# A change to a kernel

A Trainium2 kernel in Tile. Each change is traced through the code before it is run; then its result is given, and at the end why.

## The inputs

From the reference program:

~~~python
D_MODEL = 1024
BATCH = 1
SEQ = 512
DEPTH = 1
D_RNN = 1344
RNN_BLOCKS = 16
RNN_BLOCK_W = D_RNN // RNN_BLOCKS
RNN_CONV_W = 4
LRU_C = 8.0
N_HEADS = 16
N_KV = 4
HEAD_DIM = 64
GROUP = N_HEADS // N_KV
CMP_LEN = 32
CMP_STRIDE = 16
CMP_HIDDEN = 128
SEL_LEN = 64
N_SELECT = 16
WINDOW = 512
Q_BLOCK = 64
D_FF = 3 * D_MODEL
FFN_CONV_W = 3
EPS = 1e-6
NEG = -1e30
FORCE = 1e6
kernel_name = 'hybrid_rglru_nsa_convffn'
_drawn_inputs = setup_inputs
def setup_inputs(seed: int = 0) -> dict:
    key = jax.random.key(seed)
    k = jax.random.split(key, 28)
    def nrm(kk, shape, scale):
        return jax.random.normal(kk, shape, jnp.float32) * scale
    d, hd = D_MODEL, HEAD_DIM
    n_in = 2 * D_RNN + N_HEADS * hd + 6 * N_KV * hd + 3 * N_HEADS + 2 * d
    u = jax.random.uniform(k[9], (D_RNN,), jnp.float32, 0.9, 0.999)
    sg = u ** (1.0 / LRU_C)
    lam = jnp.log(sg) - jnp.log1p(-sg)
    return {
        'x': nrm(k[0], (BATCH, SEQ, d), 1.0),
        'norm1_g': 1.0 + nrm(k[1], (d,), 0.02),
        'w_in': nrm(k[2], (d, n_in), d ** -0.5),
        'rnn_conv_w': nrm(k[3], (RNN_CONV_W, D_RNN), RNN_CONV_W ** -0.5),
        'rnn_conv_b': nrm(k[4], (D_RNN,), 0.02),
        'rg_w_a': nrm(k[5], (RNN_BLOCKS, RNN_BLOCK_W, RNN_BLOCK_W), RNN_BLOCK_W ** -0.5),
        'rg_b_a': nrm(k[6], (D_RNN,), 0.02),
        'rg_w_x': nrm(k[7], (RNN_BLOCKS, RNN_BLOCK_W, RNN_BLOCK_W), RNN_BLOCK_W ** -0.5),
        'rg_b_x': nrm(k[8], (D_RNN,), 0.02),
        'lru_lambda': lam,
        'w_rnn_out': nrm(k[10], (D_RNN, d), D_RNN ** -0.5),
        'q_norm_g': 1.0 + nrm(k[11], (hd,), 0.02),
        'k_cmp_norm_g': 1.0 + nrm(k[12], (hd,), 0.02),
        'k_slc_norm_g': 1.0 + nrm(k[13], (hd,), 0.02),
        'k_win_norm_g': 1.0 + nrm(k[14], (hd,), 0.02),
        'cmp_pe_k': nrm(k[15], (CMP_LEN, hd), 0.1),
        'cmp_w1_k': nrm(k[16], (CMP_LEN * hd, CMP_HIDDEN), (CMP_LEN * hd) ** -0.5),
        'cmp_w2_k': nrm(k[17], (CMP_HIDDEN, hd), CMP_HIDDEN ** -0.5),
        'cmp_pe_v': nrm(k[18], (CMP_LEN, hd), 0.1),
        'cmp_w1_v': nrm(k[19], (CMP_LEN * hd, CMP_HIDDEN), (CMP_LEN * hd) ** -0.5),
        'cmp_w2_v': nrm(k[20], (CMP_HIDDEN, hd), CMP_HIDDEN ** -0.5),
        'w_attn_out': nrm(k[21], (N_HEADS * hd, d), (N_HEADS * hd) ** -0.5),
        'w_out': nrm(k[22], (d, d), d ** -0.5),
        'norm2_g': 1.0 + nrm(k[23], (d,), 0.02),
        'w_up': nrm(k[24], (d, 2 * D_FF), d ** -0.5),
        'ffn_conv_w': nrm(k[25], (FFN_CONV_W, 2 * D_FF), FFN_CONV_W ** -0.5),
        'ffn_conv_b': nrm(k[26], (2 * D_FF,), 0.02),
        'w_down': nrm(k[27], (D_FF, d), D_FF ** -0.5),
    }
def setup_inputs(seed=0):
    import zlib
    import numpy as np
    out = dict(_drawn_inputs(seed))
    spreads = {}
    factors = {'norm1_g': 6.662,
     'rg_b_a': 24.75,
     'rg_b_x': 8.0,
     'q_norm_g': 8.0,
     'k_cmp_norm_g': 50.155,
     'k_slc_norm_g': 8.0,
     'k_win_norm_g': 8.0,
     'cmp_pe_k': 8.0,
     'cmp_pe_v': 27.536,
     'norm2_g': 15.532,
     'ffn_conv_b': 15.375,
     'rnn_conv_b': 3.635}
    for name, (base, spread) in spreads.items():
        noise = np.random.default_rng([zlib.crc32(name.encode()), seed]).standard_normal(out[name].shape)
        drawn = base * np.exp(spread * noise) if base else spread * noise
        out[name] = jnp.asarray(drawn.astype(out[name].dtype))
    for name, factor in factors.items():
        out[name] = (out[name] * factor).astype(out[name].dtype)
    return out
~~~

## The kernel

This version passes the check below. Parts that the changes do not touch are left out, as marked.

~~~python
from contextlib import ExitStack
import numpy as np
import concourse.bass as bass
import concourse.tile as tile
from concourse import mybir
F32 = mybir.dt.float32
F32R = mybir.dt.float32r
I32 = mybir.dt.int32
AF = mybir.ActivationFunctionType
ALU = mybir.AluOpType
AX = mybir.AxisListType
PSUM = bass.MemoryType.PSUM
S = 512
D = 1024
D_RNN = 1344
D_FF = 3072
CH = 126
NCH = 11
NEG = -8e30
EPS = 1e-6
KO = D // 128
FC = D_FF // 128
P_G1, P_G2, P_KS, P_KW, P_KC, P_QG = 0, 8, 16, 17, 18, 19
P_CW, P_CB, P_BA, P_BX, P_LAM = 20, 64, 75, 86, 97
P_FW, P_FB = 108, 252
NP_ = 300
C_ID, C_ONE, C_MASK, C_CM, C_C01, C_BO, C_RM = 0, 128, 256, 768, 896, 1024, 1026
NC_ = 1030
MGR_IN = 8
FILLS = [("q", 2), ("q", 3), ("qn", 1), ("mga", 0), ("mga", 1), ("k", 1), ("kf", 2), ("q", 4), ("q", 5), ("qn", 2),
         ("v", 1), ("mga", 2), ("q", 6), ("mga", 3), ("kf", 3), ("q", 7), ("qn", 3)]
FILLS += [("mga", c) for c in range(4, 8)] + [("mgr", c) for c in range(MGR_IN)]
# ... lines 33 to 39 stand in the diff
RT_L = 10
RES = 0
# ... lines 42 to 57 stand in the diff
             ("rgate", 0), ("rx", 5), ("rgate", 1), ("rgate", 2), ("rgate", 3), ("rx", 6), ("gelu", 0),
             ("rg", 2), ("rx", 7), ("rx", 8), ("rg", 3), ("scan", 1),
             ("rx", 9), ("rgate", 4), ("rgate", 5), ("rx", 10), ("rgate", 6), ("rgate", 7), ("gelu", 1),
             ("rg", 4), ("rg", 5), ("scan", 2), ("rgate", 8), ("rgate", 9), ("rgate", 10), ("gelu", 2)]
def weight_plan():
    p = [("kc", 0, 1024), ("kc", 1, 1024), ("vc", 0, 1024), ("vc", 1, 1024)]
    p += [("ks", 0, 1024), ("kw", 0, 1024), ("w1k", 0, 1024), ("w1k", 1, 1024), ("q", 0, 1024)]
    p += [("w1v", 0, 1024), ("w1v", 1, 1024), ("q", 1, 1024), ("w2", 0, 192)]
    p += [("v0", 0, 912), ("v0", 1, 912), ("v0", 2, 608)]
    for k, c in FILLS:
        if k == "k":
            p += [("ks", c, 1024), ("kw", c, 1024)]
        elif k == "v":
            p += [("v1", 0, 1024), ("v1", 1, 1024)]
        elif k in ("q", "mga", "mgr"):
            p.append((k, c, 1024))
    p += [("ao", c, 1024) for c in range(8)]
    p += [(k, c, 256 if (k, c) == ("rg", 5) else 1024) for k, c in RNN_STEPS if k not in ("scan", "gelu")]
    for m in range(8):
        p += [("mgr", m, 1024)] * (m >= MGR_IN) + [("ro", 2 * m, 768), ("ro", 2 * m + 1, 640)]
    p += [("wo", c, 1024) for c in range(8)]
    for j in range(FC):
        p += [("up", j, 1024), ("up", FC + j, 1024)]
    p += [("dn", c, 1024) for c in range(24)]
    return p
PLAN = weight_plan()
WIDX = {(n, c): i for i, (n, c, _) in enumerate(PLAN)}
def drain(g):
    while True:
        try:
            next(g)
        except StopIteration as e:
            return e.value
class Kern:
    def __init__(self, tc, nc, a, out, dbg=None):
# ... lines 93 to 98 stand in the diff
        raw = (rp or self.wp).tile([128, 1024], F32, name="wraw", bufs=1 if rp else 2)
        hi = self.wp.tile([128, 1024], F32R, name="whi", bufs=3)
        lo = self.wp.tile([128, 1024], F32R, name="wlo", bufs=3)
        return raw, hi, lo
    def _wprep(self, i, rp=None, pri=WPRI):
        nc = self.nc
        name, c, n = PLAN[i]
        raw, hi, lo = self.wtiles(rp)
        nc.sync.dma_start(raw[:, :n], self.a["w"][i, :, :n])
# ... lines 108 to 113 stand in the diff
        while self.wpos <= min(i + ahead, len(PLAN) - 1):
            self._wprep(self.wpos)
            self.wpos += 1
        return self.wready.pop((name, c))
    def mm3(self, ps, wt, cols, rhs, first, last):
        nc = self.nc
        wh, wl = wt
        xh, xl = rhs
        nc.tensor.matmul(ps, wh[:, cols], xh, start=first, stop=False)
        nc.tensor.matmul(ps, wh[:, cols], xl, start=False, stop=False)
        nc.tensor.matmul(ps, wl[:, cols], xh, start=False, stop=last)
    def proj_g(self, name, c):
        wt = self.w(name, c)
        ps = self.mmps()
        for k in range(KO):
            self.mm3(ps, wt, slice(128 * k, 128 * k + 128), (self.xh[:, k], self.xl[:, k]), k == 0, k == KO - 1)
            yield
        return ps
    def mmps(self):
        if self.early is None:
            return self.ps.tile([128, S], F32, name="mm", bufs=self.mmb)
        tag = EARLY[self.early]
        self.early += 1
        return self.ps.tile([128, S], F32, name="em", tag={"m": "mm", "S": "S"}[tag], bufs={"m": 2, "S": 3}[tag])
    def proj(self, name, c):
        return drain(self.proj_g(name, c))
    def split(self, hi, lo, src):
        self.nc.scalar.copy(hi, src)
        self.nc.vector.tensor_sub(lo, src, hi.bitcast(F32))
    def rsqrt(self, y, m, t):
        v = self.nc.vector
        v.tensor_scalar(y.bitcast(I32), m.bitcast(I32), -0.5, 1597463007.0, op0=ALU.mult, op1=ALU.add)
        v.tensor_mul(t, y, y)
        v.tensor_mul(t, t, m)
        v.scalar_tensor_tensor(t, t, -10.0 / 3, t, ALU.add, ALU.mult)
        v.scalar_tensor_tensor(y, t, 5.0, y, ALU.add, ALU.mult)
# ... lines 150 to 157 left out
    def norm_sq(self, k, x, pool):
# ... lines 159 to 166 left out
        if k == KO - 1:
            self.sqs = [pool.tile([128, S], F32R, name=n) for n in ("sqh", "sql")]
            self.split(*self.sqs, self.sqa)
    def norm_sum(self, msp):
        for n, sq in enumerate(self.sqs):
# ... lines 172 to 178 left out
    def build(self):
        tc, nc, a = self.tc, self.nc, self.a
        tp = lambda name, **kw: tc.tile_pool(name=name, bufs=1, reuse_waits="tile", **kw)
        L = ExitStack()
        with L:
            self.cst = L.enter_context(tp("cst"))
            self.wp = L.enter_context(tp("wp"))
            xp = L.enter_context(tp("xp"))
# ... lines 187 to 190 left out
                    self.mg[n, c] = drp.tile([128, S], F32, name=f"{n}{c}")
            self.pp = self.cst.tile([128, NP_], F32, name="pp")
            self.cc = self.cst.tile([128, NC_], F32, name="cc")
            self.ones = self.cst.tile([128, 128], F32R, name="ones")
            self.rstd = self.cst.tile([128, S], F32, name="rstd")
            self.rstdt = self.cst.tile([128, 4], F32, name="rstdt")
            nc.scalar.dma_start(self.pp, a["pp"])
            self.ident = self.cc[:, C_ID:C_ID + 128]
            self.xh = xp.tile([128, KO, S], F32R, name="xh")
            self.xl = xp.tile([128, KO, S], F32R, name="xl")
            if True:
                R2 = ExitStack()
                with R2:
                    with tp("at") as self.at, ExitStack() as at_ps, tc.manual_schedule(engines={mybir.EngineType.PE}):
                        self.ps = at_ps.enter_context(tp("psA", space=PSUM))
                        self.mmb = 2
                        self.early = 0
                        with tp("ea1", side="right") as self.ea:
                            pss = self.norm1()
                        with tp("ea2", side="right") as self.ea:
                            self.before_heads(pss)
                        self.early = None
                        otp = R2.enter_context(tp("otp", side="right"))
                        self.ot = otp.tile([128, KO, S], F32, name="ot")
                        self.mgo = at_ps.enter_context(tp("mgo"))
                        self.pool_lo = POOL_LO
                        with tp("hd") as self.hd:
                            fills = self.heads()
                        otl = R2.enter_context(tp("otl", side="right"))
                        self.out_split(otl)
                        for _ in fills:
                            self.tick()
                        self.pool_lo = False
                    mgp = L.enter_context(tp("mgp"))
                    self.ma = mgp.tile([128, KO, S], F32, name="ma")
                    PB = ExitStack()
                    self.ps = PB.enter_context(tp("psB", space=PSUM))
                    self.mmb = 7
                    self.attn_out()
                with tp("hgp", side="right") as hgp:
                    self.hgh = hgp.tile([128, NCH, S], F32R, name="hgh")
                    self.hgl = hgp.tile([128, NCH, S], F32R, name="hgl")
                    with tp("rnn") as self.rn:
                        self.rnn()
                    with tp("mrg") as self.mr:
                        self.mh = self.mr.tile([128, KO, S], F32R, name="mh")
                        self.ml = self.mr.tile([128, KO, S], F32R, name="ml")
                        self.merge()
                        self.xn = mgp.tile([128, KO, S], F32, name="xn", tag="ma")
                        self.w_out()
            with tp("ff") as self.ff:
                self.ffn()
            PB.close()
    def run(self, g):
        while True:
            try:
                next(g)
            except StopIteration as e:
                return e.value
            self.tick()
    def norm1(self):
        nc, a, at = self.nc, self.a, self.ea
        self.queue = []
        x = at.tile([128, KO, S], F32, name="x")
        msp = self.ps.tile([128, S], F32, name="msp", tag="O", bufs=1)
        warm = self.ea.tile([128, S], F32R, name="warm")
        nc.vector.memset(warm.bitcast(F32), 0.0)
        wt = [self.wtiles(), self.wtiles()]
        n = 256
        c = [slice(n * j, n * j + n) for j in range(4)]
        for j in range(4):
            for i in range(2):
                nc.sync.dma_start(wt[i][0][:, c[j]], a["w"][i, :, c[j]])
                nc.sync.dma_start(x[:, 2 * j + i], a["x"][:, 2 * j + i])
        for _ in range(WARM):
            nc.tensor.matmul(msp, warm[:, 0:128], warm, start=True, stop=True)
        nc.vector.memset(self.ones.bitcast(F32), 1.0)
        pss = [self.mmps() for _ in range(2)]
        for j in range(4):
            for i in range(2):
                k = 2 * j + i
                raw, hi, lo = wt[i]
                self.split(hi[:, c[j]], lo[:, c[j]], raw[:, c[j]])
                self.norm_in(k, x[:, k], P_G1)
                if i == 1:
                    for kk in (k - 1, k):
                        for ps, w in zip(pss, wt):
                            self.mm3(ps, w[1:], slice(128 * kk, 128 * kk + 128), (self.xh[:, kk], self.xl[:, kk]),
                                     kk == 0, kk == KO - 1)
                if k == KO - 1:
                    self._wprep(2, self.ea, W2PRI)
                    nc.sync.dma_start(self.cc, a["cc"])
                if k >= SQ_D:
                    self.norm_sq(k - SQ_D, x[:, k - SQ_D], at)
        self.wpos = 2
        self.wpos = 3
        for k in range(KO - SQ_D, KO):
            self.norm_sq(k, x[:, k], at)
        g = self.proj_g("vc", 0)
        for _ in range(NS_L):
            next(g)
        self.norm_sum(msp)
        pss.append(drain(g))
        self.norm_fin(msp, at)
        self.rstd2t = self.cst.tile([128, 4], F32, name="rstd2t")
        def rest():
            pt = self.ps.tile([128, S], F32, name="T", bufs=2)
            for t in range(4):
                nc.tensor.transpose(pt[:, 128 * t:128 * t + 128], self.rstd[:, 128 * t:128 * t + 128], self.ident)
            nc.vector.tensor_copy(self.rstdt, pt.rearrange("p (t c) -> p t c", t=4)[:, :, 0])
            nc.vector.tensor_mul(self.rstd2t, self.rstdt, self.rstdt)
            nc.vector.tensor_scalar(self.rstd2t, self.rstd2t, 1.0 / 64, None, op0=ALU.mult)
        self.later(RT_L, rest)
        return pss
    def before_heads(self, pss):
        nc, at = self.nc, self.at
        self.gkq = self.cst.tile([128, 3], F32, name="gkq")
# ... lines 308 to 321 stand in the diff
        self.run(self.v_pair0())
    def later(self, n, f):
        self.queue.append([n, f])
    def tick(self):
        for e in self.queue:
            e[0] -= 1
        while self.queue and self.queue[0][0] <= 0:
            self.queue.pop(0)[1]()
    def heads(self):
        fills = self.fills()
        due = [0.0, 0]
        def fill(n):
            due[0] += n
            while due[0] >= 1:
                due[0] -= 1
                if due[1] < 128 + 8 * MGR_IN - RES:
                    next(fills, None)
                    due[1] += 1
                self.tick()
        S0 = self.scores(0)
# ... lines 342 to 358 stand in the diff
                            next(nx)
                            fill(1)
                    next(at, None)
                    if step == CMP_AT and h % 4 == 3 and h < 15:
                        self.cmp_scores(h // 4 + 1)
                    for _ in range(ns):
                        next(nx, None)
                    fill(FILL_RATE)
                if h < 15:
                    cur = drain(nx)
                drain(at)
        return fills
    def fills(self):
        nc = self.nc
        for kind, c in FILLS:
            if kind == "q":
                yield from self.q_proj(c)
            elif kind == "qn":
                self.later(QN_L, lambda c=c: self.q_norm(c))
            elif kind == "k":
                yield from self.k_pair(c)
            elif kind == "kf":
                self.later(1, lambda c=c: self.k_fin(c))
            elif kind == "v":
                yield from self.v_pair(c)
            else:
                ps = yield from self.proj_g(kind, c)
                g = self.mgo.tile([128, S], F32, name="mgo", bufs=2)
                nc.vector.tensor_mul(g, ps, self.rstd)
                nc.sync.dma_start(self.mg[kind, c], g)
    def compress_in(self, kind, pss):
        nc, at = self.nc, self.ea
        f = at.tile([128, 4, 8, 35], F32, name="cf", bufs=1)
        nc.sync.dma_start(f[:, :, :, 32:35], self.a["pe" + kind])
        for c in range(2):
# ... lines 394 to 396 left out
            for g in range(2):
                for par in range(2):
                    o = slice(64 * par, 64 * par + 64)
                    i = slice(64 * g, 64 * g + 64)
# ... lines 401 to 406 left out
    def compress_hid(self, kind):
        nc, at = self.nc, self.ea
        ch = getattr(self, "ch" + kind)
        ps = self.mmps()[:, 0:272].rearrange("p (s g i) -> p s g i", s=2, g=4)
        for m in range(16):
            if m % 8 == 0:
                wh, wl = self.w("w1" + kind, m // 8)
            col = slice(128 * (m % 8), 128 * (m % 8) + 128)
# ... lines 415 to 429 left out
        if kind == "k":
            self.hk = at.tile([128, 2, 128], F32R, name="hk")
            self.split(self.hk[:, 0], self.hk[:, 1], hid.rearrange("p g i -> p (g i)"))
# ... lines 433 to 437 left out
    def compress_out(self):
# ... lines 439 to 441 left out
        ps = self.mmps()[:, 0:256].rearrange("p (g d) -> p g d", g=4)
# ... lines 443 to 449 left out
        self.split(self.vc2[:, 0], self.vc2[:, 1], ps)
        yield
        ps = self.mmps()[:, 0:128]
        self.mm3(ps, (w2h, w2l), slice(0, 128), (hk[:, 0], hk[:, 1]), True, True)
# ... lines 454 to 460 left out
        def rest():
# ... lines 462 to 467 left out
            self.split(self.kcs[:, :, 0], self.kcs[:, :, 1], kv)
        self.later(2, rest)
    def head_ms(self, ps, dst):
# ... lines 471 to 479 left out
        self.later(MS_L, rest)
# ... lines 481 to 489 left out
    def k_pair(self, p):
# ... lines 491 to 493 left out
        for x, name in enumerate(("ks", "kw")):
# ... lines 495 to 498 left out
            raws.append(raw)
# ... lines 500 to 515 left out
        self.later(KL1, lambda: scale(0))
        self.later(KL1, lambda: expand(1))
        self.later(KL2, lambda: scale(1))
        self.kraw[p] = raws
    def k_fin(self, g):
# ... lines 521 to 524 left out
        i = slice(64 * (g % 2), 64 * (g % 2) + 64)
        o = slice(64 - i.start, 128 - i.start)
        for x, raw in enumerate(self.kraw[g // 2]):
# ... lines 528 to 531 left out
    def q_proj(self, c):
        nc, at = self.nc, self.at
        ps = yield from self.proj_g("q", c)
# ... lines 535 to 537 left out
        for g in range(2):
            q = at.tile([128, S], F32R, name="qs", bufs=QS_B)
            i = slice(64 * g, 64 * g + 64)
            o = slice(64 - 64 * g, 128 - 64 * g)
# ... lines 542 to 548 left out
    def v_pair0(self):
        nc, at = self.nc, self.at
        n, kk = 304, 3
        pss = [self.ps.tile([128, n], F32, name="v0", tag=t, bufs=b) for t, b in (("S", 3), ("S", 3), ("O", 1), ("S", 3))]
        for k in range(KO):
            if k % kk == 0:
                wh, wl = self.w("v0", k // kk)
            col = slice(n * (k % kk), n * (k % kk) + n)
            for t in range(4):
                tok = slice(128 * t, 128 * t + 128)
# ... lines 559 to 577 left out
    def v_pair(self, p):
        nc, at = self.nc, self.at
        n, kk = 256, 4
        ws = [self.w(f"v{p}", j, ahead=0) for j in range(2)]
        for t in range(4):
            ps = self.ps.tile([128, n], F32, name="mm", bufs=self.mmb)
            for k in range(KO):
                wh, wl = ws[k // kk]
                col = slice(n * (k % kk), n * (k % kk) + n)
                tok = slice(128 * t, 128 * t + 128)
# ... lines 588 to 593 left out
    def cmp_scores(self, g):
        nc, at = self.nc, self.at
        s = self.hd.tile([128, 4, 4, 32], F32, name="cs", bufs=1)
        lo = self.hd.tile([128, 4, 4, 32], F32, name="cl", bufs=1)
        cm = self.cc[:, C_CM:C_CM + 128].rearrange("p (o t i) -> p o t i", o=1, t=4)
        c01 = self.cc[:, C_C01:C_C01 + 128].rearrange("p (t i) -> p t i", t=4)
        for r2 in range(2):
            ps = self.ps.tile([128, 2, 4, 64], F32, name="S", bufs=3)
            for r in range(2):
                q = self.qs[4 * g + 2 * r2 + r]
                for t in range(4):
                    nc.tensor.matmul(ps[:, r, t], q[:, 128 * t:128 * t + 128],
                                     self.kcs[:, g].rearrange("p s i -> p (s i)"), start=True, stop=True)
            hh = slice(2 * r2, 2 * r2 + 2)
            nc.vector.tensor_copy(lo[:, hh], ps[:, :, :, 32:64])
            for r in range(2):
                nc.vector.tensor_tensor(s[:, 2 * r2 + r], ps[:, r, :, 0:32], lo[:, 2 * r2 + r], ALU.add)
        for r in range(4):
            nc.gpsimd.tensor_tensor(s[:, r], s[:, r], cm[:, 0], ALU.add)
        s3 = s.rearrange("p r t i -> p (r t) i")
        l3 = lo.rearrange("p r t i -> p (r t) i")
        m = self.hd.tile([128, 16], F32, name="cmx", bufs=2)
        nc.vector.tensor_reduce(m, s3, axis=AX.X, op=ALU.max)
        b16 = lambda t: t.rearrange("p (a o) -> p a o", o=1).to_broadcast([128, 16, 32])
        rqt = self.hd.tile([128, 4, 4], F32, name="rqt", bufs=2)
        nc.vector.tensor_copy(rqt, self.rq[g].rearrange("p t r -> p r t"))
        nc.gpsimd.tensor_tensor(s3, s3, b16(m), ALU.subtract)
        nc.gpsimd.tensor_tensor(s3, s3, b16(rqt.rearrange("p r t -> p (r t)")), ALU.mult)
        nc.scalar.activation(s3, s3, AF.Exp)
        sm = self.hd.tile([128, 16], F32, name="csm", bufs=2)
        nc.vector.tensor_reduce(sm, s3, axis=AX.X, op=ALU.add)
        nc.vector.reciprocal(sm, sm)
        gv = self.G.rearrange("p t (h x) -> p x h t", x=3)[:, 0, 4 * g:4 * g + 4]
        sm3 = sm.rearrange("p (r t) -> p r t", r=4)
        nc.vector.tensor_tensor(sm3, sm3, gv, ALU.mult)
        for r in range(4):
            nc.gpsimd.tensor_tensor(s[:, r], s[:, r], c01, ALU.mult)
        p = self.hd.tile([128, 4, 4, 32], F32, name="cl", bufs=1)
        nc.gpsimd.tensor_tensor(p.rearrange("p t r i -> p r t i"), s,
                                sm.rearrange("p (r t o) -> p r t o", r=4, o=1).to_broadcast([128, 4, 4, 32]), ALU.mult)
        self.cp = p
    def cmp_probs(self, g):
# ... lines 636 to 642 left out
        with self.tc.high_priority(HPRI):
            self.split(ph, pl, T)
# ... lines 645 to 650 left out
    def scores(self, h):
# ... lines 652 to 661 left out
        for i, xs in ((0, (0, 1)), (1, (0, 1)), (2, (0,)), (3, (0,)), (2, (1,)), (3, (1,))):
# ... lines 663 to 665 left out
            ps = self.ps.tile([128, len(xs), n], F32, name="S", bufs=3)
            nc.tensor.matmul(ps, qt, kh[:, xs[0]:xs[-1] + 1, 0:n], start=True, stop=False)
            nc.tensor.matmul(ps, qt, kl[:, xs[0]:xs[-1] + 1, 0:n], start=False, stop=True)
            for x in xs:
                s[i, x] = self.hd.tile([128, n], F32, name=f"s{i}", bufs=4)
                nc.vector.tensor_tensor_reduce(s[i, x], ps[:, x - xs[0]], mask, 1.0, -3e38, ALU.add, ALU.max,
                                               mx[:, x, i:i + 1])
            if i == 3:
                x = xs[0]
# ... lines 675 to 685 left out
    def attend(self, h, s):
# ... lines 687 to 690 left out
        def pv(lhsT, rhs, q0, last=False):
            for n, r in enumerate(rhs):
# ... lines 693 to 695 left out
        for bank in ([(0, 0)], [(0, 1), (0, 3)], [(1, 0)], [(1, 1), (1, 3)], [(0, 2), (1, 2)]):
# ... lines 697 to 704 left out
            with self.tc.high_priority(HPRI):
                self.split(th, tl, T)
# ... lines 707 to 709 left out
            pend.append([])
            off = 0
            for x, j in bank:
                n = S - 128 * j
                pend[-1].append((self.V[(p, j)][:, 2 * x + g % 2], (th[:, off:off + n], tl[:, off:off + n]), 128 * j))
# ... lines 715 to 723 left out
        o = slice(64 * (h % 2), 64 * (h % 2) + 64)
# ... lines 725 to 727 left out
    def out_split(self, otl):
        self.oh = otl.tile([128, KO, S], F32R, name="oh")
        self.ol = otl.tile([128, KO, S], F32R, name="ol")
        for k in range(KO):
            self.split(self.oh[:, k], self.ol[:, k], self.ot[:, k])
    def attn_out(self):
# ... lines 734 to 737 left out
            self.tab(self.ma[:, k], self.ma[:, k], AF.Sigmoid)
        for m in range(8):
            wt = self.w("ao", m)
            ps = self.ps.tile([128, S], F32, name="mm", bufs=self.mmb)
            for k in range(KO):
                self.mm3(ps, wt, slice(128 * k, 128 * k + 128), (oh[:, k], ol[:, k]), k == 0, k == KO - 1)
            nc.vector.tensor_mul(self.ma[:, m], ps, self.ma[:, m])
    def tab(self, *args, **kw):
        with self.tc.issue_after(self.last_tab.ins):
            self.last_tab = self.nc.scalar.activation(*args, **kw)
    def lru_c8(self):
        nc, rn = self.nc, self.at
        lam = self.pp[:, P_LAM:P_LAM + NCH]
        c8 = self.cst.tile([128, NCH], F32, name="c8")
        t = rn.tile([128, NCH], F32, name="lt")
        y = rn.tile([128, NCH], F32, name="ly")
        s = rn.tile([128, NCH], F32, name="ls")
        v = nc.vector
        v.tensor_scalar(t, lam, -1.0, None, op0=ALU.mult)
        v.tensor_tensor(t, t, lam, ALU.max)
        self.tab(y, t, AF.Exp, scale=-1.0)
        v.tensor_scalar(t, y, 2.0, None, op0=ALU.add)
        v.reciprocal(t, t)
        v.tensor_mul(s, y, t)
        v.tensor_mul(t, s, s)
        v.tensor_scalar(y, t, 2.0 / 19, 2.0 / 17, op0=ALU.mult, op1=ALU.add)
        for n in range(15, 0, -2):
            v.tensor_mul(y, y, t)
            v.tensor_scalar(y, y, 2.0 / n, None, op0=ALU.add)
        v.tensor_mul(y, y, s)
        v.tensor_scalar(t, lam, 0.0, None, op0=ALU.min)
        v.tensor_sub(t, t, y)
        v.tensor_scalar(c8, t, 8.0, None, op0=ALU.mult)
        return c8
    def rnn(self):
# ... lines 773 to 791 stand in the diff
            n = len(xs)
            res = []
            for o in range(n):
                c = 2 * t + o
# ... lines 796 to 804 stand in the diff
                self.tab(r, pss[0], AF.Sigmoid, bias=pc(P_BA, c))
                self.tab(iv, pss[1], AF.Sigmoid, bias=pc(P_BX, c))
                nc.vector.tensor_mul(iv, iv, xs[o][0])
                res.append((c, r, iv))
            return res
        def scan(batch):
            av = {}
            for c, r, iv in batch:
# ... lines 813 to 819 stand in the diff
                self.tab(r, r, AF.Sqrt, scale=-1.0)
                nc.vector.tensor_mul(iv, iv, r)
                nc.vector.tensor_tensor_scan(iv, av[c], iv, 0.0, ALU.mult, ALU.add)
                hc[c] = iv
        gs = {}
        def rgate(c):
            ps = self.proj("rgate", c)
            gs[c] = rn.tile([128, S], F32, name="g", bufs=4)
            nc.vector.tensor_mul(gs[c], ps, self.rstd)
        def gelu(cs):
            for c in cs:
                self.tab(gs[c], gs[c], AF.Gelu_apprx_tanh)
                nc.vector.tensor_mul(gs[c], gs[c], hc[c])
                self.split(self.hgh[:, c], self.hgl[:, c], gs[c])
        xs = {}
        for step in RNN_STEPS:
            kind, n = step
            if kind == "rx":
                xs[n] = rx(n)
            elif kind == "rg":
                hs[n] = gates(n, [xs[c] for c in range(2 * n, min(2 * n + 2, NCH))])
            elif kind == "scan":
                scan(sum((hs[t] for t in range(2 * n, 2 * n + 2)), []))
            elif kind == "rgate":
                rgate(n)
            else:
                gelu(range(4 * n, min(4 * n + 4, NCH)))
    def merge(self):
        nc, mr = self.nc, self.mr
        for m in range(8):
            sg = mr.tile([128, S], F32, name="sg", bufs=3)
            if m < MGR_IN:
                nc.sync.dma_start(sg, self.mg["mgr", m])
            else:
                pg = self.proj("mgr", m)
                nc.vector.tensor_mul(sg, pg, self.rstd)
            ws = [self.w("ro", 2 * m), self.w("ro", 2 * m + 1)]
            nc.scalar.activation(sg, sg, AF.Sigmoid)
            ps = self.ps.tile([128, S], F32, name="mm", bufs=self.mmb)
            for c in range(NCH):
                kk = c % 6
                self.mm3(ps, ws[c // 6], slice(128 * kk, 128 * kk + 128), (self.hgh[:, c], self.hgl[:, c]),
                         c == 0, c == NCH - 1)
            nc.vector.tensor_mul(sg, ps, sg)
            nc.vector.tensor_add(sg, sg, self.ma[:, m])
            self.split(self.mh[:, m], self.ml[:, m], sg)
    def w_out(self):
        nc, mr = self.nc, self.mr
        msp = self.ps.tile([128, S], F32, name="misc")
        for m in range(8):
            wt = self.w("wo", m)
            ps = self.ps.tile([128, S], F32, name="mm", bufs=self.mmb)
            for k in range(KO):
                self.mm3(ps, wt, slice(128 * k, 128 * k + 128), (self.mh[:, k], self.ml[:, k]), k == 0, k == KO - 1)
            xr = mr.tile([128, S], F32, name="xr", bufs=2)
            nc.sync.dma_start(xr, self.a["x"][:, m])
            nc.vector.tensor_add(self.xn[:, m], ps, xr)
        for m in range(8):
            self.norm_in(m, self.xn[:, m], P_G2)
        for m in range(8):
            self.norm_sq(m, self.xn[:, m], mr)
        self.norm_sum(msp)
        self.norm_fin(msp, mr)
    def ffn(self):
        nc, ff = self.nc, self.ff
        fh = ff.tile([128, FC, S], F32R, name="fh")
        fl = ff.tile([128, FC, S], F32R, name="fl")
        pc = lambda base, c: self.pp[:, base + c:base + c + 1]
        nu = 2 * FC
        def up(c):
            ps = self.proj("up", c)
            u = ff.tile([128, S + 2], F32, name="u", bufs=2)
            nc.gpsimd.memset(u[:, 0:2], 0.0)
            nc.vector.tensor_mul(u[:, 2:], ps, self.rstd)
            y = ff.tile([128, S], F32, name="y", bufs=4)
            nc.scalar.activation(y, u[:, 2:], AF.Identity, bias=pc(P_FB, c), scale=pc(P_FW, 2 * nu + c))
            for j in range(2):
                nc.vector.scalar_tensor_tensor(y, u[:, j:j + S], pc(P_FW, j * nu + c), y, ALU.mult, ALU.add)
            return y
        for j in range(FC):
# ... lines 900 to 903 left out
            self.split(fh[:, j], fl[:, j], yg)
        for m in range(8):
            ps = self.ps.tile([128, S], F32, name="mm", bufs=self.mmb)
            for k3 in range(3):
                wt = self.w("dn", 3 * m + k3)
                for k in range(8):
                    kk = 8 * k3 + k
                    self.mm3(ps, wt, slice(128 * k, 128 * k + 128), (fh[:, kk], fl[:, kk]), kk == 0, kk == FC - 1)
# ... lines 912 to 914 left out
def lay_out(i):
    f = np.float32
    w_in = np.asarray(i["w_in"])
    sizes = [D_RNN, D_RNN, 1024] + [256] * 6 + [48, 1024, 1024]
    names = ["rx", "rgate", "q", "kc", "vc", "ks", "vs", "kw", "vw", "ng", "mgr", "mga"]
# ... lines 920 to 925 left out
    chans = [slice(CH * c, min(CH * c + CH, D_RNN)) for c in range(NCH)]
    def pad_cols(w):
        z = np.zeros((w.shape[0], 128), f)
        z[:, :w.shape[1]] = w
        return z
    ro = np.zeros((128, NCH, 1024), f)
    for c, s in enumerate(chans):
        ro[:s.stop - s.start, c] = i["w_rnn_out"][s]
    def gate_block(w, co, ci):
        z = np.zeros((128, 128), f)
        for n in range(16):
            a0, a1 = max(84 * n, chans[ci].start), min(84 * n + 84, chans[ci].stop)
            b0, b1 = max(84 * n, chans[co].start), min(84 * n + 84, chans[co].stop)
            if a0 < a1 and b0 < b1:
                z[a0 - chans[ci].start:a1 - chans[ci].start, b0 - chans[co].start:b1 - chans[co].start] = \
                    w[n, a0 - 84 * n:a1 - 84 * n, b0 - 84 * n:b1 - 84 * n]
        return z
    W = np.zeros((len(PLAN), 128, 1024), f)
    for t, (n, c, cols) in enumerate(PLAN):
        if n in ("rx", "rgate"):
            b = kmaj(pad_cols(wi[n][:, chans[c]]))
        elif n in ("q", "kc", "vc", "ks", "kw", "mgr", "mga"):
            b = kmaj(wi[n][:, 128 * c:128 * c + 128])
        elif n == "v0":
            v = np.concatenate([wi["vs"][:, :128], wi["vw"][:, :128], wi["ng"]], 1)
            b = kmaj(v)[:, 3 * c:3 * c + 3]
        elif n == "v1":
            v = np.concatenate([wi["vs"][:, 128:], wi["vw"][:, 128:]], 1)
            b = kmaj(v)[:, 4 * c:4 * c + 4]
        elif n in ("w1k", "w1v"):
            b = kmaj(np.asarray(i["cmp_w1_" + n[2]]))[:, 8 * c:8 * c + 8]
        elif n == "w2":
            w2k, w2v = np.asarray(i["cmp_w2_k"]), np.asarray(i["cmp_w2_v"])
            b = np.concatenate([w2k, w2k, w2v], 1)
        elif n == "ao":
# ... lines 961 to 967 stand in the diff
        elif n == "wo":
            b = kmaj(np.asarray(i["w_out"])[:, 128 * c:128 * c + 128])
        elif n == "up":
            b = kmaj(np.asarray(i["w_up"])[:, 128 * c:128 * c + 128])
        else:
            m, k3 = divmod(c, 3)
            b = kmaj(np.asarray(i["w_down"])[:, 128 * m:128 * m + 128])[:, 8 * k3:8 * k3 + 8]
        W[t, :, :cols] = b.reshape(128, cols)
    pp = np.zeros((128, NP_), f)
    pp[:, P_G1:P_G1 + 8] = np.asarray(i["norm1_g"]).reshape(8, 128).T
    pp[:, P_G2:P_G2 + 8] = np.asarray(i["norm2_g"]).reshape(8, 128).T
    for col, n in ((P_KS, "k_slc_norm_g"), (P_KW, "k_win_norm_g"), (P_KC, "k_cmp_norm_g"), (P_QG, "q_norm_g")):
        pp[:, col] = np.tile(np.asarray(i[n]), 2)
    for c, s in enumerate(chans):
        n = s.stop - s.start
        for j in range(4):
            pp[:n, P_CW + j * NCH + c] = i["rnn_conv_w"][j, s]
        pp[:n, P_CB + c] = i["rnn_conv_b"][s]
        pp[:n, P_BA + c] = i["rg_b_a"][s]
        pp[:n, P_BX + c] = i["rg_b_x"][s]
        pp[:n, P_LAM + c] = i["lru_lambda"][s]
    nu = 2 * FC
    for j in range(3):
        pp[:, P_FW + j * nu:P_FW + (j + 1) * nu] = np.asarray(i["ffn_conv_w"])[j].reshape(nu, 128).T
    pp[:, P_FB:P_FB + nu] = np.asarray(i["ffn_conv_b"]).reshape(nu, 128).T
    cc = np.zeros((128, NC_), f)
    cc[:, C_ID:C_ID + 128] = np.eye(128)
    cc[:, C_ONE:C_ONE + 128] = 1.0
    ar = np.arange(128)
    cc[:, C_MASK + 384:C_MASK + 512] = np.where(ar[None, :] <= ar[:, None], 0.0, NEG)
    tok = 128 * np.arange(4)[None, :, None] + ar[:, None, None]
    blk = np.arange(32)[None, None, :]
    ok = (16 * blk + 31 <= tok) & (blk < 31)
    cc[:, C_CM:C_CM + 128] = np.where(ok, 0.0, NEG).reshape(128, 128)
    cc[:, C_C01:C_C01 + 128] = ok.reshape(128, 128)
# ... lines 1003 to 1005 left out
    def pe_pad(pe):
        p = np.asarray(pe).reshape(2, 8, 2, 64).transpose(2, 3, 1, 0).reshape(128, 1, 8, 2)
        z = np.zeros((128, 4, 8, 3), f)
        z[..., :2] = p
        return z
    x = np.asarray(i["x"])[0].T.reshape(8, 128, S).transpose(1, 0, 2)
    arrays = {"w": W, "pp": pp, "cc": cc, "pek": pe_pad(i["cmp_pe_k"]), "pev": pe_pad(i["cmp_pe_v"]),
              "x": x}
    return {k: np.ascontiguousarray(v) for k, v in arrays.items()}
def kernel(**inputs):
# ... lines 1016 to 1025 left out
    y = np.asarray(r.results[0]["out_0"])
    return np.ascontiguousarray(y.transpose(1, 0, 2).reshape(D, S).T)[None]
~~~

## The check

Each version is built for the chip and then run in the instruction-level simulator with its race detector on. The run must end, and the outputs must be finite and agree with the reference within bounds. A version can fail by a data race, a semaphore race, a deadlock, NaN or inf, wrong values, a read of memory that it has not written, or a refusal by the build. The simulator fills memory that was never written with NaN and refuses most reads of bytes that still belong to an earlier tile. Tile gives a tile its slot at its first write; tiles of one tag take their slots in the order in which the code first writes them, while other ready work may be reordered; a deadlock over slots is found when the kernel is built. The race detector takes semaphore waits and drains, with what follows from them, as order. Queue order serves between TensorE's matmuls and transposes, except in the row-tile case below; on another engine it does not order a compute instruction's write after an earlier compute instruction's read, whatever the distance. It also counts as data races, when nothing orders them, two engines on one PSUM bank and 32-partition quadrant, reads included; two matmuls from different row tiles of one tiling mode into one bank and quadrant; and two Pool instructions in which different Q7 cores both read or both write the same 16 partitions, the cores being counted from each operand's start partition. A wait on an engine's compute instruction covers its earlier compute instructions. Most reads of SBUF or PSUM bytes last written under another tensor's name are refused, padding included.

## Change 1, to the kernel above

~~~diff
--- before.py
+++ after.py
@@ -33,7 +33,7 @@
 FILL_RATE = 1.85
 LAG = 2
 CSTEP = 4
-PRO = 6
+PRO = 5
 QS_B = 8
 PTH_B = PTL_B = 5
 NS_L = 4
@@ -42,16 +42,22 @@
 SWAP = 0
 WARM = 10
 SQ_D = 2
+ST_B = 2
+TM_B = 2
+XC_B = 4
+XH_B = 3
+STQ = "sync"
+EP = 2
 EARLY = "mmSSSmmSSmSm"
 W2PRI = 20
-KL1 = 10
-KL2 = 16
-MS_L = 4
+KL1 = 12
+KL2 = 14
+MS_L = 3
 QN_L = 6
 HPRI = 200
 SCALE = "any"
 WPRI = 0
-CMP_AT = 2
+CMP_AT = 3
 STEPS = (1, 1, 2, 2, 0, 0)
 POOL_LO = True
 RNN_STEPS = [("rx", 0), ("rx", 1), ("rx", 2), ("rg", 0), ("rx", 3), ("rx", 4), ("rg", 1), ("scan", 0),
@@ -93,6 +99,7 @@
         self.tc, self.nc, self.a, self.out = tc, nc, a, out
         self.dbg = dbg or {}
         self.wpos = 0
+        self.stq = getattr(nc, STQ)
         self.pool_lo = False
         self.wready = {}
     def wtiles(self, rp=None):
@@ -108,6 +115,8 @@
         with self.tc.high_priority(pri):
             nc.scalar.copy(hi[:, :n], raw[:, :n])
             (nc.gpsimd if self.pool_lo else nc.vector).tensor_sub(lo[:, :n], raw[:, :n], hi[:, :n].bitcast(F32))
+        if name == "rg" and n == 1024:
+            self.stq.dma_start(hi[84:126, 512:], lo[84:126, 512:])
         self.wready[(name, c)] = (hi, lo)
     def w(self, name, c, ahead=1):
         i = WIDX[(name, c)]
@@ -308,14 +317,18 @@
         nc.vector.tensor_scalar(self.gkq, self.pp[:, P_KS:P_KS + 3], self.pp[:, P_QG:P_QG + 1], None, op0=ALU.mult)
         self.G = at.tile([128, 4, 48], F32, name="G")
         self.kfull, self.kraw, self.qs, self.rq, self.V, self.qms = {}, {}, {}, {}, {}, {}
+        self.pool_lo = EP == 0
         self.run(self.compress_in("k", pss[:2]))
         self.run(self.compress_in("v", pss[2:]))
+        self.pool_lo = EP <= 1
         self.run(self.k_pair(0))
+        self.pool_lo = EP <= 2
         self.run(self.compress_hid("k"))
         self.run(self.q_proj(0))
         self.later(1, lambda: self.k_fin(0))
         self.later(1, lambda: self.k_fin(1))
         self.run(self.compress_hid("v"))
+        self.pool_lo = EP <= 3
         self.run(self.q_proj(1))
         self.later(4, lambda: self.q_norm(0))
         self.run(self.compress_out())
@@ -342,17 +355,17 @@
         for _ in range(6):
             next(S0, None)
             fill(1)
+        self.cmp_scores(0)
         cur = drain(S0)
         fill(PRO)
         self.last_tab = self.last_exp
         self.c8 = self.lru_c8()
-        self.cmp_scores(0)
         if True:
             for h in range(16):
                 nx = self.scores(h + 1) if h < 15 else iter(())
                 at = self.attend(h, cur)
                 for step, ns in enumerate(STEPS):
-                    if step == CSTEP and h % 4 == 0:
+                    if step == (CSTEP if h else CSTEP + 1) and h % 4 == 0:
                         self.cmp_probs(h // 4)
                     if h == 0 and step == 0:
                         for _ in range(SWAP):
@@ -773,19 +786,24 @@
         nc, rn = self.nc, self.rn
         pc = lambda base, c: self.pp[:, base + c:base + c + 1]
         c8 = self.c8
-        hs, hc = {}, {}
+        hs, hc, st = {}, {}, {}
         def rx(c):
             ps = self.proj("rx", c)
             u = rn.tile([128, S + 3], F32, name="u", bufs=2)
             nc.gpsimd.memset(u[:, 0:3], 0.0)
             nc.vector.tensor_mul(u[:, 3:], ps, self.rstd)
-            xc = rn.tile([128, S], F32, name="xc", bufs=5)
+            xc = rn.tile([128, S], F32, name="xc", bufs=XC_B)
             nc.scalar.activation(xc, u[:, 3:], AF.Identity, bias=pc(P_CB, c), scale=pc(P_CW, 3 * NCH + c))
             for j in range(3):
                 nc.vector.scalar_tensor_tensor(xc, u[:, j:j + S], pc(P_CW, j * NCH + c), xc, ALU.mult, ALU.add)
-            xch = rn.tile([128, S], F32R, name="xch", bufs=4)
-            xcl = rn.tile([128, S], F32R, name="xcl", bufs=4)
+            xch = rn.tile([128, S], F32R, name="xch", bufs=XH_B)
+            xcl = rn.tile([128, S], F32R, name="xcl", bufs=XH_B)
             self.split(xch, xcl, xc)
+            if (c ^ 1) < NCH:
+                st[c ^ 1] = rn.tile([128, S], F32R, name="st", bufs=ST_B)
+                i = slice(0, 42) if c % 2 else slice(84, 126)
+                for j, x in enumerate((xch, xcl, xch)):
+                    self.stq.dma_start(st[c ^ 1][42 * j:42 * j + 42], x[i])
             return xc, xch, xcl
         def gates(t, xs):
             wt = self.w("rg", t)
@@ -796,9 +814,10 @@
                 pss = []
                 for gi in range(2):
                     ps = self.ps.tile([128, S], F32, name="mm", bufs=self.mmb)
-                    for i in range(n):
-                        b = (gi * n + o) * n + i
-                        self.mm3(ps, wt, slice(128 * b, 128 * b + 128), xs[i][1:], i == 0, i == n - 1)
+                    b = gi * n + o
+                    self.mm3(ps, wt, slice(128 * b, 128 * b + 128), xs[o][1:], True, n == 1)
+                    if n == 2:
+                        nc.tensor.matmul(ps, wt[0][0:126, 512 + 128 * b:640 + 128 * b], st[c][0:126], start=False, stop=True)
                     pss.append(ps)
                 r = rn.tile([128, S], F32, name="r", bufs=6)
                 iv = rn.tile([128, S], F32, name="iv", bufs=6)
@@ -813,7 +832,7 @@
                 av[c] = rn.tile([128, S], F32, name="a", bufs=4)
                 self.tab(av[c], r, AF.Exp, scale=c8[:, c:c + 1])
                 self.tab(r, r, AF.Tanh, scale=c8[:, c:c + 1])
-                tm = rn.tile([128, S], F32, name="tm", bufs=2)
+                tm = rn.tile([128, S], F32, name="tm", bufs=TM_B)
                 nc.vector.tensor_mul(tm, av[c], av[c])
                 nc.vector.scalar_tensor_tensor(r, tm, 1.0, r, ALU.add, ALU.mult)
             for c, r, iv in batch:
@@ -961,7 +980,14 @@
             b = kmaj(np.asarray(i["w_attn_out"])[:, 128 * c:128 * c + 128])
         elif n == "rg":
             cs = range(2 * c, min(2 * c + 2, NCH))
-            b = np.stack([gate_block(np.asarray(i[w]), co, ci) for w in ("rg_w_a", "rg_w_x") for co in cs for ci in cs], 1)
+            b = [gate_block(np.asarray(i[w]), co, co) for w in ("rg_w_a", "rg_w_x") for co in cs]
+            if len(cs) == 2:
+                for w in ("rg_w_a", "rg_w_x"):
+                    for co in cs:
+                        z = gate_block(np.asarray(i[w]), co, co ^ 1)
+                        k = slice(84, 126) if co % 2 else slice(0, 42)
+                        b.append(np.concatenate([z[k], z[k], z[k], np.zeros((2, 128), f)]))
+            b = np.stack(b, 1)
         elif n == "ro":
             m, half = divmod(c, 2)
             b = ro[:, 6 * half:6 * half + 6, 128 * m:128 * m + 128]
~~~

### Trace

1. The diff, hunk by hunk.
   - Constants: `PRO` 6→5, `KL1` 12, `KL2` 14, `MS_L` 3, `CMP_AT` 3. New `ST_B`, `TM_B`, `XC_B`, `XH_B`, `STQ = "sync"`, `EP = 2`.
   - `__init__`: `self.stq` is `nc.sync`.
   - `_wprep`: for a 1024-column `rg` block, a DMA `lo[84:126, 512:]` → `hi[84:126, 512:]`.
   - `before_heads`: `pool_lo` switches on part-way.
   - `heads`: `cmp_scores(0)` moves ahead of `drain(S0)`. For head 0, `cmp_probs(0)` moves to step 5.
   - `rx`: rings `xc` 4, `xch`/`xcl` 3, a new ring `st` of 2, and three DMAs into `st` for each of chunks 0 to 9.
   - `gates`: one packed matmul with K=126 replaces the three cross-chunk ones.
   - `scan`: `TM_B` keeps the value 2.
   - `lay_out`: the `rg` block is repacked.

2. `later` timings. `tick` decrements every entry but pops only `self.queue[0]`, so callbacks run first in, first out. With the new numbers `scale(0)` and `expand(1)` come due at 12 and `scale(1)` at 14. `k_fin(0)`, queued later with delay 1, still waits behind them. `self.kraw[p] = raws` is set when `k_pair` ends, before `k_fin` can pop. The order of callbacks is unchanged.

3. `PRO` and fills. Before the loop there are 6+5=11 units. The loop adds 16·6·1.85=177.6, about 188 against the cap of 128+64=192. The rest drains through `for _ in fills`. Only one unit shifts.

4. `EP = 2`. `pool_lo` is False for both `compress_in` runs (`2 == 0`) and `k_pair(0)` (`2 <= 1`), then True from `compress_hid("k")`. The Pool instruction is `tensor_sub(lo, raw, hi)` on SBUF from partition 0. Every Q7 core stays on its own 16 partitions, and no operand is in PSUM. The same form already runs during heads.

5. Moved `cmp_scores(0)`. It reads `self.qs[0..3]`, made by `q_proj(0)` and `q_proj(1)`, then `self.kcs`, `self.rq[0]` and `self.G`. The `kcs` callback has delay 2 and `q_norm(0)` delay 4. `v_pair0` runs under `run`, and six `fill(1)` calls tick again before the move point. Its two "S" tiles are evacuated by its own copies. The inner lines of `scores` and `v_pair0` are left out, so their exact yields are not judged. `cmp_probs(0)` at step 5 is within the six `STEPS`, and comes long before `cmp_scores(1)` at head 3, which rewrites `cs`.

6. Are the packed weights right? `CH` is 126 and a block is 84. Chunk 0 holds block 0 and rows 84..125 with half of block 1. Chunk 1 holds the other half in rows 0..41. For `co = 0` the other input is chunk 1 and k is `slice(0, 42)`; for `co = 1` it is chunk 0 and k is `slice(84, 126)`. Each cross block is three copies of 42 rows plus 2 zero rows, 128 in all. Diagonals sit at columns 0..511 and crosses at `512 + 128*b`, with the same b = 2·gi+o. Chunks 8 and 9 repeat this. Chunk 10 starts at 1260 = 84·15 and holds block 15 alone, so two blocks fill 256 columns. The indices agree.

7. Do the products agree? `rx(c)` writes `st[c ^ 1]` as xh, xl, xh at rows 0, 42, 84. The stationary rows are hi, hi and, after the `_wprep` DMA, lo. The sum is hi·xh + hi·xl + lo·xh, the same as `mm3`. Rows 0..125 are written under the name `st`, and `st[c][0:126]` reads no more. The group starts with the diagonal and stops on the packed matmul, or on `n == 1` for `rg` 5.

8. Can the rings lock? `xch` is live for chunks 0,1,2 at `rg` 0; 2,3,4 can be live through `rg` 1; then 4,5,6, then 6,7,8, then 8,9,10. Three slots suffice, and four for `xc`. For `st`, `rx(2)` wants a slot held by `st[1]` or `st[0]`, both read by `rg` 0. When `rx(2)` calls `w` with ahead=1, `rg` 0's load and its fix DMA are already traced, and `rg` 0 needs nothing that waits for the new `st` slot. `rx(4)`/`rg` 1, `rx(6)`/`rg` 2 and `rx(8)`/`rg` 3 have the same pattern. No cycle appears.

9. Are the new accesses ordered? The fix DMA writes `hi` after the ScalarE copy and reads `lo` after the subtraction; all are tile accesses, so waits are placed. The DMAs into `st` read `xch`/`xcl` after `split` in the same way. Partitions 84 and 42 as DMA starts need no quadrant alignment, and each source and destination has 42 rows. Per partition, `st` adds 4 KiB while `xc`, `xch` and `xcl` give back 6 KiB.

10. Is the operand legal for its issuing engine? `hi` and `lo` come from `wtiles` as F32R, `st` is `rn.tile([128, S], F32R, name="st", bufs=ST_B)`, and `xch`, `xcl` are F32R. None carries `.bitcast(F32)` in the new `dma_start` calls. The Trainium skill's page "DMA: Bandwidth & Descriptors" says that a casting DMA may be issued only from GpSimd, that this is enforced at build time, and that a float32r source is taken as float32, which makes any float32r destination a cast. Here both sides are float32r and the engine is `nc.sync`. By that statement the source becomes float32, the destination stays float32r, and the DMA is a cast on a hardware-generated queue.

11. Does a printed line close it? The other printed sync and scalar DMAs write F32 tiles: `raw`, `x`, `self.cc`, `self.pp`, `f`, `sg`, `xr`, and the DRAM tile from F32 `g`. `warm` and `ones` are memset through a bitcast to F32. No printed DMA in the passing code lands in F32R. The interiors of `k_fin` and `q_proj` are left out and cannot be used either way.

12. Weighing. Algebra, indices, rings and ordering close in steps 2 to 9. The point left is the float32r destination on sync in `_wprep` and `rx`, met while the kernel is built and on every schedule. It rests on one skill statement about how the builder classes float32r; the consistent retuning of many constants speaks for a version that had been run. The forecast is a refusal by the build, with considerable doubt. If that DMA is accepted, the riskiest new access is the `st` slot reuse, closed in step 8, since nothing that `rg` 0 needs waits for the new slot.

Verdict before the run: the build refuses it (chance of passing: 42 in 100).

### Result

The version was refused by the build.

~~~text
ValueError: only gpsimd can initiate dmas that cast (dtypes that differ, or float32r to float32r), but attempted to cast in_=AP(tensor=Tile(name='xch_4687', shape=VecI64([128, 512]), dtype=dt.float32r, base_partition=0, manual_sbuf_range=None, manual_base_name=None, donated_from=None), offset=43008, ap=[[512, 42], [1, 512]], const_val=None, runtime_checks=(), dep_tracking_offset=None) to out=AP(tensor=Tile(name='st_4691', shape=VecI64([128, 512]), dtype=dt.float32r, base_partition=0, manual_sbuf_range=None, manual_base_name=None, donated_from=None), offset=0, ap=[[512, 42], [1, 512]], const_val=None, runtime_checks=(), dep_tracking_offset=None)
  line 1050, in kernel: Kern(tc, nc, aps, out).build()
  line 243, in build: self.rnn()
  line 857, in rnn: xs[n] = rx(n)
  line 806, in rx: self.stq.dma_start(st[c ^ 1][42 * j:42 * j + 42], x[i])
~~~

## Trying a fix

Step 10 found this fault. The message names `xch_4687` and `st_4691`, both float32r, at offsets 43008 = 84·512 and 0 with 42 rows: the first copy of `rx(0)`, on sync. `_wprep` holds the same slip for 1024-column `rg` blocks. Both DMAs need float32 views on both sides, which keep the bytes and the queue.

~~~diff
--- before.py
+++ after.py
@@ -117,5 +117,5 @@
             (nc.gpsimd if self.pool_lo else nc.vector).tensor_sub(lo[:, :n], raw[:, :n], hi[:, :n].bitcast(F32))
         if name == "rg" and n == 1024:
-            self.stq.dma_start(hi[84:126, 512:], lo[84:126, 512:])
+            self.stq.dma_start(hi[84:126, 512:].bitcast(F32), lo[84:126, 512:].bitcast(F32))
         self.wready[(name, c)] = (hi, lo)
     def w(self, name, c, ahead=1):
@@ -804,5 +804,5 @@
                 i = slice(0, 42) if c % 2 else slice(84, 126)
                 for j, x in enumerate((xch, xcl, xch)):
-                    self.stq.dma_start(st[c ^ 1][42 * j:42 * j + 42], x[i])
+                    self.stq.dma_start(st[c ^ 1][42 * j:42 * j + 42].bitcast(F32), x[i].bitcast(F32))
             return xc, xch, xcl
         def gates(t, xs):
~~~

All four operands become float32, so neither DMA is a cast. The bytes come from `split` or the weight preparation and are already float32r values; `ones` and `warm` likewise feed matmuls after writes through float32 views. No tile, count or order changes. What remains is what the refusal hid: slot waits of `st`, `xch` and `xc`, the packed product, and the moved `cmp_scores(0)`. Steps 5 to 9 give no printed fault there, so a pass is likely. Chance of passing: 86 in 100.

The patched version passed the check.

The run confirms that both kinds of DMA are accepted with float32 views, and that the rings of 2, 3 and 4 slots and the packed product pass together. The patch cures the fault; the patched version was not run on a chip. It gives up nothing of the change: queue, waits and slot counts stay. The `_wprep` hunk was not tested alone. That both sides need the view agrees with the message: dtypes that differ are a cast too, and a view on the destination alone would leave float32r to float32; it was not tried. `STQ = "gpsimd"` would be another place to meet the message's rule.

## Why change 1 failed

The deciding rule comes from the message, and the Trainium skill's page "DMA: Bandwidth & Descriptors" agrees: equal float32r dtypes at both ends still make a casting DMA, and casts belong to the GpSimd queue. The kernel before the change had neither of the two new DMAs, so its build met no such refusal.

On a chip. The build refuses this version, so no program exists and nothing reaches a chip.

The trace in hindsight. The forecast was right, and by the true cause. Step 10 decided it, from the dtypes at both ends and the skill page's float32r sentence; step 11 found no printed line that closes it. One detail of step 5 is loosely worded: the two "S" tiles are those of `cmp_scores`, while the `pss` line of `v_pair0` takes three tiles with the tag "S" and one with "O"; the verdict did not rest on it. Step 12 named `_wprep` and `rx` together without saying which is met first; by the plan it is `rx(0)`. The refusal settles the doubt in step 12 whether the builder treats equal float32r ends as a cast. The patched version bears out the conclusion of step 8, since it passes with 2 `st` slots, 3 `xch`/`xcl` slots and 4 `xc` slots, and the sums and orders of steps 6, 7 and 9 pass with it. Step 5 rested partly on left-out lines, whose exact yields it did not judge, and step 12's remark on retuned constants was a guess.

To carry over. When a change adds a DMA between float32r tiles, check the issuing queue: equal float32r dtypes at both ends still count as a cast, which only gpsimd may initiate.
